# A change to a kernel

A Trainium2 kernel in Tile for eight cores. Each change is traced through the code before it is run; then its result is given, and at the end why.

## The inputs

From the reference program:

~~~python
D_MODEL = 2048
BATCH = 1
SEQ = 256
DEPTH = 1
CHUNK = 64
WINDOW = 128
WINDOW_CHUNKS = WINDOW // CHUNK
ATTN_WIDTH = D_MODEL // 2
ATTN_HEAD_DIM = 64
ATTN_HEADS = ATTN_WIDTH // ATTN_HEAD_DIM
ATTN_KV_HEADS = max(1, ATTN_HEADS // 8)
ATTN_KV_WIDTH = ATTN_KV_HEADS * ATTN_HEAD_DIM
RET_WIDTH = D_MODEL - ATTN_WIDTH
RET_HEADS = 4
RET_HEAD_DIM = RET_WIDTH // RET_HEADS
D_MIX = ATTN_WIDTH + RET_WIDTH
D_FF = ((8 * D_MODEL // 3 + 255) // 256) * 256
ROPE_BASE = 10000.0
EPS = 1e-6
IN_SPLITS = (ATTN_WIDTH, ATTN_KV_WIDTH, ATTN_KV_WIDTH, RET_WIDTH, RET_WIDTH, RET_WIDTH, RET_WIDTH)
D_IN = sum(IN_SPLITS)
kernel_name = 'hybrid_swa_sink_retention_macaron'
_drawn_inputs = setup_float32
def setup_float32(seed: int = 0) -> dict:
    key = jax.random.key(0)
    ks = jax.random.split(key, 16)
    def normal(k, shape, scale):
        return jax.random.normal(k, shape, jnp.float32) * scale
    return {
        'x': normal(ks[0], (BATCH, SEQ, D_MODEL), 1.0),
        'norm_ffn1_w': 1.0 + normal(ks[1], (DEPTH, D_MODEL), 0.02),
        'ffn1_w_gate': normal(ks[2], (DEPTH, D_MODEL, D_FF), D_MODEL ** -0.5),
        'ffn1_w_up': normal(ks[3], (DEPTH, D_MODEL, D_FF), D_MODEL ** -0.5),
        'ffn1_w_down': normal(ks[4], (DEPTH, D_FF, D_MODEL), D_FF ** -0.5),
        'norm_mix_w': 1.0 + normal(ks[5], (DEPTH, D_MODEL), 0.02),
        'w_in': normal(ks[6], (DEPTH, D_MODEL, D_IN), D_MODEL ** -0.5),
        'attn_sinks': normal(ks[7], (DEPTH, ATTN_HEADS), 1.0),
        'ret_gn_w': 1.0 + normal(ks[8], (DEPTH, RET_WIDTH), 0.02),
        'w_out': normal(ks[9], (DEPTH, D_MIX, D_MODEL), D_MIX ** -0.5),
        'norm_ffn2_w': 1.0 + normal(ks[10], (DEPTH, D_MODEL), 0.02),
        'ffn2_w_gate': normal(ks[11], (DEPTH, D_MODEL, D_FF), D_MODEL ** -0.5),
        'ffn2_w_up': normal(ks[12], (DEPTH, D_MODEL, D_FF), D_MODEL ** -0.5),
        'ffn2_w_down': normal(ks[13], (DEPTH, D_FF, D_MODEL), D_FF ** -0.5),
        'norm_final_w': 1.0 + normal(ks[14], (D_MODEL,), 0.02),
    }
def setup_float32(seed=0):
    import zlib
    import numpy as np
    out = dict(_drawn_inputs(seed))
    spreads = {}
    factors = {'norm_ffn1_w': 5.322,
     'norm_mix_w': 3.399,
     'attn_sinks': 171.817,
     'ret_gn_w': 64.432,
     'norm_ffn2_w': 32.869,
     'norm_final_w': 21.64}
    for name, (base, spread) in spreads.items():
        noise = np.random.default_rng([zlib.crc32(name.encode()), seed]).standard_normal(out[name].shape)
        drawn = base * np.exp(spread * noise) if base else spread * noise
        out[name] = __import__('jax').numpy.asarray(drawn.astype(out[name].dtype))
    for name, factor in factors.items():
        out[name] = (out[name] * factor).astype(out[name].dtype)
    return out
def setup_inputs():
    return {k: jnp.asarray(v).astype(jnp.bfloat16) for k, v in setup_float32(0).items()}
~~~

## The kernel

This version passes the check below.

~~~python
import numpy as np
import ml_dtypes
import concourse.bass as bass
import concourse.tile as tile
from concourse import mybir
from contextlib import ExitStack
BF = mybir.dt.bfloat16
F32 = mybir.dt.float32
ACTF = mybir.ActivationFunctionType
ALU = mybir.AluOpType
AX = mybir.AxisListType
ET = mybir.EngineType
GRP = [list(range(8))]
D = 2048
KT = 16
EPS = 1e-6
def input_shard_spec():
    c8 = ("core_a", "core_b", "hbm")
    return {
        "ffn1_w_gate": (None, None, c8),
        "ffn1_w_up": (None, None, c8),
        "ffn1_w_down": (None, c8, None),
        "ffn2_w_gate": (None, None, c8),
        "ffn2_w_up": (None, None, c8),
        "ffn2_w_down": (None, c8, None),
    }
def _tables():
    s = np.arange(256, dtype=np.float64)
    inv = 10000.0 ** (-np.arange(0, 256, 2, dtype=np.float64) / 256.0)
    ang = inv[:, None] * s[None, :]
    trig = np.stack([np.cos(ang), np.sin(ang)], axis=1).astype(np.float32)
    gam = 1.0 - 2.0 ** (-5.0 - np.arange(4, dtype=np.float64))
    m = np.arange(128)[:, None]
    n = np.arange(128)[None, :]
    dec = np.zeros((4, 128, 2, 128), np.float32)
    for h in range(4):
        dec[h, :, 0, :] = np.where(n >= m, gam[h] ** np.maximum(n - m, 0), 0.0) / 16.0
        dec[h, :, 1, :] = gam[h] ** (n + 128 - m) / 16.0
    i = np.arange(128)
    ident = np.eye(128, dtype=np.float32)
    same_p = (i[:, None] % 16 == i[None, :] % 16).astype(np.float32)
    sel = np.zeros((128, 2, 32), np.float32)
    for a in range(2):
        sel[:, a, :] = (i[:, None] % 16 + a * 16 == np.arange(32)[None, :])
    e8 = np.zeros((128, 2, 128), np.float32)
    e8[:8, 0] = (i[None, :] // 16 == np.arange(8)[:, None])
    e8[:8, 1] = (i[None, :] % 8 == np.arange(8)[:, None])
    small = np.concatenate([ident, sel.reshape(128, 64), e8.reshape(128, 256)], axis=1).astype(ml_dtypes.bfloat16)
    perm = (i[:, None] == (i[None, :] % 8) * 16 + i[None, :] // 8)
    same_q = (i[:, None] // 8 == i[None, :] // 8)
    sel16 = (i[:, None] % 16 == np.arange(16)[None, :])
    identf = np.eye(128)
    sums = np.concatenate([same_p, same_q, 2.0 * perm, identf, sel16], axis=1).astype(np.float32)
    return trig.reshape(128, 512), dec.reshape(4, 128, 256), sums, small
def kernel(tc, ins, outs):
    nc = tc.nc
    trig_np, dec_np, samep_np, small_np = _tables()
    trig_d = nc.inline_tensor(trig_np, name="trig_tab")
    dec_d = nc.inline_tensor(dec_np, name="dec_tab")
    samep_d = nc.inline_tensor(samep_np, name="samep_tab")
    small_d = nc.inline_tensor(small_np, name="small_tab")
    pid = nc.partition_id()
    with ExitStack() as es:
        cst = es.enter_context(tc.tile_pool(name="cst", bufs=1))
        wp = es.enter_context(tc.tile_pool(name="wp", bufs=1))
        act = es.enter_context(tc.tile_pool(name="act", bufs=1))
        wk = es.enter_context(tc.tile_pool(name="wk", bufs=3))
        ps = es.enter_context(tc.tile_pool(name="ps", bufs=1, space=bass.MemoryType.PSUM))
        NB = {"gu": 5, "dn": 2, "ex": 1}
        def bank(tag, dtype=F32, shape=(128, 512), name=None):
            return ps.tile(list(shape), dtype, name=name or tag, tag=tag, bufs=NB[tag])
        es.enter_context(tc.manual_schedule(engines={ET.PE, ET.DVE, ET.Activation, ET.Pool, ET.SP}))
        paced = []
        def wload(out, in_, pace=0, after=None):
            i = nc.sync.dma_start(out=out, in_=in_)
            if after is None and pace and len(paced) >= pace:
                after = paced[-pace]
            if after is not None:
                tc.add_manual_dep(i.ins, after.ins.name,
                                  mybir.DependencyInfo(mybir.DependencyClass.Sync, mybir.DependencyReason.DATA),
                                  reason="bounded weight queue")
            paced.append(i)
            return i
        x = ins["x"][0]
        small = cst.tile([128, 448], BF, name="small")
        xin = [wk.tile([128, D], BF, name=f"xin{h}", tag="big4", bufs=5) for h in range(2)]
        nw3s = {0: cst.tile([16, 128], BF, name="nw3"), 16: cst.tile([32, 128], BF, name="nw2")}
        nc.sync.dma_start(out=xin[0][:, 0:1024], in_=x[0:128, 0:1024])
        nc.scalar.dma_start(out=small[:], in_=small_d[:, :])
        nc.scalar.dma_start(out=nw3s[0][:], in_=ins["norm_ffn1_w"].rearrange("o (k p) -> (o k) p", p=128))
        nc.sync.dma_start(out=xin[0][:, 1024:2048], in_=x[0:128, 1024:2048])
        ident = small[:, 0:128]
        sel = small[:, 128:192].rearrange("p (a c) -> p a c", a=2)
        e8 = [small[0:8, 192:320], small[0:8, 320:448]]
        def gu_weights(pref, pace, hook=None):
            g = ins[pref + "_w_gate"][0].rearrange("(k p) c -> p k c", p=128)
            u = ins[pref + "_w_up"][0].rearrange("(k p) c -> p k c", p=128)
            slabs = []
            for s in range(8):
                t = wp.tile([128, 2, 2, 704], BF, name=f"wgu{s}", tag=f"wgu{s}")
                p = pace + 1 if pace and s >= 4 else pace
                wload(t[:, :, 0, :], g[:, 2 * s:2 * s + 2, :], p)
                wload(t[:, :, 1, :], u[:, 2 * s:2 * s + 2, :], p)
                slabs.append(t)
                if hook is not None:
                    hook(s)
            return slabs
        def dn_weights(pref, pace):
            dn = ins[pref + "_w_down"][0]
            wd = []
            wdt = wp.tile([128, 2, 512], BF, name="wdt", tag="wdt")
            for q in range(4):
                t = wp.tile([128, 5, 512], BF, name=f"wd{q}", tag=f"wd{q}")
                src = dn[0:640, q * 512:(q + 1) * 512].rearrange("(t p) c -> p t c", p=128)
                if pace:
                    wload(t[:, 0:3, :], src[:, 0:3, :], pace)
                    wload(t[:, 3:5, :], src[:, 3:5, :], pace)
                else:
                    wload(t[:], src, pace)
                wd.append(t)
                if q == 0:
                    for b in range(2):
                        wload(wdt[b * 64:b * 64 + 64, :, :], dn[640:704, :].rearrange("p (a b c) -> p a b c", b=2, c=512)[:, :, b, :], pace)
            return wd, wdt
        def hook1(s):
            if s == 0:
                for c in (0, 1024):
                    nc.sync.dma_start(out=xin[1][:, c:c + 1024], in_=x[128:256, c:c + 1024])
            if s == 1:
                for j, nm in enumerate(("norm_mix_w", "norm_ffn2_w")):
                    nc.sync.dma_start(out=nw3s[16][j * 16:16 + j * 16, :], in_=ins[nm].rearrange("o (k p) -> (o k) p", p=128))
        S1 = gu_weights("ffn1", 0, hook1)
        samep = cst.tile([128, 528], F32, name="samep")
        nc.sync.dma_start(out=samep[:], in_=samep_d[:, :])
        identf, sel16 = samep[:, 384:512], samep[:, 512:528]
        nws = cst.tile([8, 256], BF, name="nws")
        nc.sync.dma_start(out=nws[:], in_=ins["norm_final_w"].rearrange("(g c) -> g c", c=256))
        hd = pid // 2
        kv = pid // 4
        wd1, wdt1 = dn_weights("ffn1", 0)
        trig = cst.tile([128, 2, 256], F32, name="trig")
        nc.sync.dma_start(out=trig[:], in_=trig_d[:, :].rearrange("p (a s) -> p a s", a=2))
        dec = cst.tile([128, 2, 128], F32, name="dec")
        nc.sync.dma_start(out=dec[:], in_=dec_d[bass.ds(hd, 1), :, :].rearrange("o p (a s) -> (o p) a s", a=2))
        gnw = cst.tile([128, 128], BF, name="gnw")
        nc.sync.dma_start(out=gnw[:], in_=ins["ret_gn_w"][0, bass.ds(pid * 128, 128)].partition_broadcast(128))
        snk = cst.tile([128, 2], BF, name="snk")
        nc.sync.dma_start(out=snk[:], in_=ins["attn_sinks"][0, bass.ds(pid * 2, 2)].partition_broadcast(128))
        xo = [cst.tile([128, 256], BF, name=f"xo{h}") for h in range(2)]
        for h in range(2):
            nc.sync.dma_start(out=xo[h][:], in_=x[bass.ds(pid * 16 + h * 128, 16), :].rearrange("p (g c) -> g p c", c=256))
        win = wp.tile([128, KT, 1088], BF, name="win")
        wi = ins["w_in"][0].rearrange("(k p) c -> p k c", p=128)
        segs = [(128, 1280 + hd * 256, 256), (384, 2304 + hd * 256, 256), (768, 3328 + pid * 128, 128),
                (0, pid * 128, 128), (640, 1024 + kv * 64, 64), (896, 1152 + kv * 64, 64),
                (960, 4352 + pid * 128, 128)]
        for lo, src, n in segs:
            step = 4 if n > 64 else 8
            for kk in range(0, KT, step):
                wload(win[:, kk:kk + step, lo:lo + n], wi[:, kk:kk + step, bass.ds(src, n)], 4)
        wout = wp.tile([128, 2, D], BF, name="wout")
        for j in range(2):
            for c in range(0, D, 1024):
                wload(wout[:, j, c:c + 1024], ins["w_out"][0, bass.ds(pid * 128 + j * 1024, 128), c:c + 1024], 3)
        g2 = ins["ffn2_w_gate"][0].rearrange("(k p) c -> p k c", p=128)
        u2 = ins["ffn2_w_up"][0].rearrange("(k p) c -> p k c", p=128)
        S2 = []
        def load2(s, a, after=None):
            if a == 0:
                S2.append(wp.tile([128, 2, 2, 704], BF, name=f"wgu{s}", tag=f"wgu{s}"))
            wload(S2[s][:, :, a, :], (g2, u2)[a][:, 2 * s:2 * s + 2, :], 3, after)
        for i in range(3):
            load2(i // 2, i % 2)
        zer = cst.tile([128, 128], BF, name="zer")
        nc.vector.memset(zer[:], 0.0)
        ones = cst.tile([128, 128], F32, name="ones")
        nc.vector.memset(ones[:], 1.0)
        eighth = cst.tile([128, 128], F32, name="eighth")
        nc.vector.memset(eighth[:], 0.125)
        mhalf = cst.tile([128, 16], F32, name="mhalf")
        nc.vector.memset(mhalf[:], -0.5)
        onesb = cst.tile([128, 128], BF, name="onesb")
        nc.gpsimd.memset(onesb[:], 1.0)
        qind = cst.tile([128, 128], BF, name="qind")
        kmask = cst.tile([128, 128], BF, name="kmask")
        nc.gpsimd.memset(qind[:], 0.0)
        nc.gpsimd.memset(kmask[:], 0.0)
        nc.gpsimd.memset(qind[:, 0:64], 1.0)
        nc.gpsimd.memset(kmask[:, 64:128], -1e30)
        selq = cst.tile([128, 8, 128], BF, name="selq")
        nc.gpsimd.memset(selq[:], 0.0)
        for g in range(8):
            nc.gpsimd.tensor_copy(selq[:, g, g::8], small[:, 128:144])
        def rsqrt(out, v):
            nc.gpsimd.tensor_tensor(out=out, in0=v, in1=mhalf[:, 0:v.shape[1]], op=ALU.pow)
        rs_buf = [act.tile([128, D], BF, name=f"rs{h}") for h in range(2)]
        ag_buf = [act.tile([128, 8, 16, KT], BF, name=f"ag{h}") for h in range(2)]
        st_buf = [act.tile([128, 8, 6], F32, name=f"st{h}") for h in range(2)]
        rb_buf = [act.tile([128, 8, 16], F32, name=f"rb{h}") for h in range(2)]
        rf_buf = act.tile([128, 8], F32, name="rf")
        shared = [t[:] for t in rs_buf + ag_buf + st_buf + rb_buf + [rf_buf]]
        cc = es.enter_context(tc.collective(replica_groups=GRP, shared_outs=shared, sems=28))
        sems = list(cc.sems)
        def gather(dst, src, pattern, kind):
            sem = sems.pop()
            n = cc.remote_dma_broadcast_einops(dst, src, remote_sem=sem, **{kind: pattern})
            cc.wait_inc(sem, n, acquire=[dst])
        mm = nc.tensor.matmul
        aw = cst.tile([128, 1], F32, name="aw")
        nc.scalar.activation(aw[:], mhalf[:, 0:1], ACTF.Square)
        warm = bank("ex")
        for i in range(18):
            mm(warm[:, 0:128], lhsT=zer[:], rhs=zer[:], start=True, stop=True)
        w1t = cst.tile([128, 16], F32, name="w1t")
        w2t = cst.tile([128, 32], F32, name="w2t")
        def norm_cols(dst, a, b, tag="ex"):
            pnw = bank(tag, BF, (128, b - a), "pnw")
            nc.tensor.transpose(pnw[:], nw3s[a][:], ident[0:b - a, 0:b - a])
            nc.vector.tensor_copy(dst[:], pnw[:])
        warm = bank("ex")
        hT1 = [wk.tile([128, KT, 128], BF, name=f"hT1{h}", tag="big4", bufs=5) for h in range(2)]
        rbc = [cst.tile([128, 128], F32, name=f"rbc{h}") for h in range(2)]
        ssq = cst.tile([128, 2], F32, name="ssq1")
        def xpose_t(h, k4, tag):
            pt = bank(tag, BF, (128, 4, 128), "pt")
            for j in range(4):
                k = k4 * 4 + j
                nc.tensor.transpose(pt[:, j, :], xin[h][:, k * 128:(k + 1) * 128], ident)
            return pt
        def xpose_e(h, k4, pt):
            if k4 != 2:
                nc.vector.tensor_tensor(out=hT1[h][:, k4 * 4:k4 * 4 + 4, :], in0=pt[:],
                                        in1=w1t[:, k4 * 4:k4 * 4 + 4].unsqueeze(2).to_broadcast([128, 4, 128]), op=ALU.mult)
            else:
                for j in range(4):
                    k = k4 * 4 + j
                    nc.scalar.activation(hT1[h][:, k, :], pt[:, j, :], ACTF.Copy, scale=w1t[:, k:k + 1])
        def rms1_sq(h):
            junk = wk.tile([128, D], BF, name="junk", tag="big4", bufs=5)
            nc.scalar.activation(junk[:], xin[h][:], ACTF.Square, accum_out=ssq[:, h:h + 1])
        def rms1(h):
            v = wk.tile([128, 1], F32, name="v1")
            nc.vector.tensor_scalar(v[:], ssq[:, h:h + 1], 1.0 / D, EPS, ALU.mult, ALU.add)
            r = wk.tile([128, 1], F32, name="r1")
            rsqrt(r[:], v[:])
            dg = wk.tile([128, 128], F32, name="dg", tag="dg", bufs=2)
            nc.vector.tensor_scalar_mul(dg[:], ident, r[:])
            return dg
        def rms1_mm(h, dg):
            pr = bank("ex")
            mm(pr[:, 0:128], lhsT=ones[:], rhs=dg[:], start=True, stop=True)
            nc.scalar.copy(rbc[h][:], pr[:, 0:128])
        nwb = cst.tile([128, 2, 256], F32, name="nwb")
        def norm_w():
            pw = bank("ex")
            for j in range(2):
                mm(pw[:, j * 256:j * 256 + 256], lhsT=e8[j], rhs=nws[:], start=True, stop=True)
            nc.scalar.copy(nwb[:].rearrange("p j c -> p (j c)"), pw[:])
        def tail_copy(slabs, wgt, s):
            nc.vector.tensor_copy(wgt[:, 2 * s:2 * s + 2, :].rearrange("p k (a c) -> p k a c", a=2), slabs[s][:, :, :, 640:704])
        def pair_mm(pt, slabs, rhs, b, k, st, sp):
            t = slabs[k // 2]
            n = 2 if b < 2 else 1
            for j in range(n):
                c = (2 * b + j) * 128
                for gu in range(2):
                    o = (2 * j + gu) * 128
                    mm(pt[:, o:o + 128], lhsT=t[:, k % 2, gu, c:c + 128], rhs=rhs(k),
                       start=st and j == 0 and gu == 0, stop=sp and j == n - 1 and gu == 1)
        def tail_mm(pt, wgt, rhs, k, sp):
            mm(pt[:, 256:384], lhsT=wgt[:, k, :], rhs=rhs(k), start=False, stop=sp)
        def ev_scale(pt, b, rb):
            w = 512 if b < 2 else 384
            sc = wk.tile([128, 4, 128], F32, name="sc", tag="m1", bufs=3)
            nc.vector.tensor_tensor(out=sc[:, 0:w // 128, :], in0=pt[:, 0:w].rearrange("p (a t) -> p a t", t=128),
                                    in1=rb[:].unsqueeze(1).to_broadcast([128, w // 128, 128]), op=ALU.mult)
            return sc[:].rearrange("p a t -> p (a t)")
        def ev_silu(src, b):
            n = 2 if b < 2 else 1
            sg = wk.tile([128, 2, 128], F32, name="sg", tag="sg", bufs=3)
            v = src[:, 0:n * 256].rearrange("p (j g t) -> p j g t", g=2, t=128)
            nc.scalar.activation(sg[:, 0:n, :], v[:, :, 0, :], ACTF.Silu)
            r = [sg, v, None, None]
            if b == 2:
                s5 = wk.tile([64, 128], F32, name="s5", tag="s5", bufs=1)
                u5 = wk.tile([64, 128], F32, name="u5", tag="u5", bufs=1)
                nc.scalar.activation(s5[:], src[0:64, 256:384], ACTF.Silu)
                nc.scalar.copy(u5[:], src[64:128, 256:384])
                r[2:] = [s5, u5]
            return r
        def ev_mul(hid, b, r):
            n = 2 if b < 2 else 1
            sg, v, s5, u5 = r
            nc.vector.tensor_tensor(out=hid[:, 2 * b:2 * b + n, :], in0=sg[:, 0:n, :], in1=v[:, :, 1, :], op=ALU.mult)
            if b == 2:
                nc.vector.tensor_tensor(out=hid[0:64, 5, :], in0=s5[:], in1=u5[:], op=ALU.mult)
                nc.vector.tensor_tensor(out=hid[64:128, 5, :], in0=s5[:], in1=u5[:], op=ALU.mult)
        def gu_evac(pts, hid, bs, rb):
            pend = []
            for pt, b in zip(pts, bs):
                src = ev_scale(pt, b, rb) if rb is not None else pt[:]
                pend.append((b, ev_silu(src, b)))
                if len(pend) > 1:
                    ev_mul(hid, *pend.pop(0))
            for t in pend:
                ev_mul(hid, *t)
        class Down:
            def __init__(self, hid, wd, wdt, tags=("dn", "dn")):
                self.hid, self.wd, self.wdt, self.tags = hid, wd, wdt, tags
                self.send = wk.tile([128, D], BF, name="send", tag="big4", bufs=5)
                self.p = {}
            def main(self, q, t0, t1):
                if t0 == 0:
                    self.p[q] = bank(self.tags[q // 2])
                for t in range(t0, t1):
                    mm(self.p[q][:], lhsT=self.hid[:, t, :], rhs=self.wd[q][:, t, :], start=t == 0, stop=False)
            def tails(self, pair):
                for b in range(2):
                    q = pair * 2 + b
                    mm(self.p[q][:], lhsT=self.hid[b * 64:b * 64 + 64, 5, :], rhs=self.wdt[b * 64:b * 64 + 64, pair, :], start=False, stop=True)
                for b in range(2):
                    q = pair * 2 + b
                    o = self.send[:, q * 512:(q + 1) * 512]
                    if b == 0:
                        nc.vector.tensor_copy(o, self.p[q][:])
                    else:
                        nc.scalar.copy(o, self.p[q][:])
            def last_main(self, q):
                b = q % 2
                p = [bank(t) for t in ("ex", "dn")] if b else [bank("gu"), bank("gu")]
                for t in range(5):
                    for a in range(2):
                        mm(p[a][:, 0:256], lhsT=self.hid[:, t, :], rhs=self.wd[q][:, t, a * 256:a * 256 + 256], start=t == 0, stop=False)
                for a in range(2):
                    mm(p[a][:, 0:256], lhsT=self.hid[b * 64:b * 64 + 64, 5, :], rhs=self.wdt[b * 64:b * 64 + 64, 1, a * 256:a * 256 + 256], start=False, stop=True)
                o = q * 512
                nc.vector.tensor_copy(self.send[:, o:o + 256], p[0][:, 0:256])
                nc.scalar.copy(self.send[:, o + 256:o + 512], p[1][:, 0:256])
            def pair(self, pair):
                for b in range(2):
                    self.main(pair * 2 + b, 0, 5)
                self.tails(pair)
        xres = [xo[0], xo[1]]
        class Exch:
            def __init__(self, l, h, scale):
                self.l, self.h, self.scale = l, h, scale
                self.tag = "ex" if l == 0 and h == 0 else "dn"
            def send(self, snd, part, n=1024):
                a = part * n
                gather(rs_buf[self.h][:, a:a + n], snd[:, a:a + n], "R (S p) f -> S (R p) f", "rearrange")
            def resid_q(self):
                self.p = bank("gu")
                mm(self.p[:, 0:256], lhsT=samep[:, 256:384], rhs=xres[self.h][:], start=True, stop=False)
            def select_q(self, gs):
                for g in gs:
                    mm(self.p[:, 0:256], lhsT=selq[:, g, :], rhs=rs_buf[self.h][:, g * 256:(g + 1) * 256], start=False, stop=g == 7)
            def select(self, part):
                if part == 0:
                    self.p = bank("ex")
                for a in range(2):
                    for j in (2 * part, 2 * part + 1):
                        g = 2 * j + a
                        mm(self.p[32 * j:32 * j + 32, 0:256], lhsT=sel[:, a, :], rhs=rs_buf[self.h][:, g * 256:(g + 1) * 256],
                           start=a == 0, stop=a == 1)
                if part == 1:
                    self.resid()
            def resid(self):
                self.xn = xn = act.tile([128, 256], F32, name=f"xn{self.l}{self.h}", tag=f"xn{self.h}", bufs=2)
                nc.vector.scalar_tensor_tensor(out=xn[:], in0=self.p[:, 0:256], scalar=self.scale, in1=xres[self.h][:], op0=ALU.mult, op1=ALU.add)
                xres[self.h] = xn
                sq = wk.tile([128, 256], BF, name="sq", tag="sq", bufs=1)
                self.s = wk.tile([128, 1], F32, name="s")
                nc.scalar.activation(sq[:], xn[:], ACTF.Square, accum_out=self.s[:])
            def trans(self):
                p = bank("ex", F32, (128, 2, 128), "ptr")
                for j in range(2):
                    nc.tensor.transpose(p[:, j, :], self.xn[:, j * 128:(j + 1) * 128], identf)
                ho = wk.tile([128, 16, 8, 2], BF, name="ho", tag="ho", bufs=2)
                w = w2t[:, 16 * self.l:16 * self.l + 16].rearrange("p (g j) -> p j g", j=2)
                self.ho_i = nc.vector.tensor_tensor(out=ho[:].rearrange("p t g j -> p j g t"), in0=p[:].rearrange("p j (g t) -> p j g t", t=16),
                                                    in1=w.unsqueeze(3).to_broadcast([128, 2, 8, 16]), op=ALU.mult)
                gather(ag_buf[self.h][:].rearrange("p r t k -> p r (t k)"), ho[:].rearrange("p t g j -> p (t g j)"), "R p f -> S p R f", "repeat")
            def stats(self):
                p2 = bank(self.tag)
                mm(p2[:, 0:1], lhsT=samep[:, 0:128], rhs=self.s[:], start=True, stop=True)
                v = wk.tile([128, 1], F32, name="v")
                nc.vector.tensor_scalar(v[:], p2[:, 0:1], 1.0 / D, EPS, ALU.mult, ALU.add)
                r = wk.tile([128, 1], F32, name="r")
                rsqrt(r[:], v[:])
                self.ss = wk.tile([128, 16], F32, name="ss")
                nc.gpsimd.tensor_tensor(out=self.ss[:], in0=sel16, in1=r[:].to_broadcast([128, 16]), op=ALU.mult)
            def spread(self):
                p3 = bank(self.tag)
                mm(p3[:, 0:16], lhsT=eighth[:], rhs=self.ss[:], start=True, stop=True)
                r16 = wk.tile([128, 16], F32, name="r16")
                nc.scalar.copy(r16[:], p3[:, 0:16])
                gather(rb_buf[self.h][:], r16[:], "R p f -> S p R f", "repeat")
            def fstats(self):
                p2 = bank("ex")
                mm(p2[:, 0:1], lhsT=samep[:, self.h * 128:(self.h + 1) * 128], rhs=self.s[:], start=True, stop=True)
                v = wk.tile([128, 1], F32, name="v")
                nc.vector.tensor_scalar(v[:], p2[:, 0:1], 1.0 / D, EPS, ALU.mult, ALU.add)
                self.r = wk.tile([128, 1], F32, name="r")
                rsqrt(self.r[:], v[:])
            def finish_a(self):
                hn = wk.tile([128, 256], BF, name="hn", tag="hn", bufs=1)
                nc.vector.scalar_tensor_tensor(out=hn[:], in0=self.xn[:], scalar=self.r[:], in1=nwb[:, 0, :], op0=ALU.mult, op1=ALU.mult)
                gather(ag_buf[0][:].rearrange("p r t k -> p r (t k)"), hn[:], "R p f -> S p R f", "repeat")
            def store_a(self):
                for g in range(8):
                    nc.sync.dma_start(
                        out=outs[0][0, 0:128, g * 256:(g + 1) * 256].rearrange("(r p) c -> p r c", p=16),
                        in_=ag_buf[0][g * 16:(g + 1) * 16, :, :, :].rearrange("p r t k -> p r (t k)"))
            def finish_b(self):
                hn = wk.tile([128, 256], BF, name="hn", tag="hn", bufs=1)
                sq = wk.tile([128, 256], BF, name="sq", tag="sq", bufs=1)
                self.s = wk.tile([128, 1], F32, name="s")
                nc.vector.scalar_tensor_tensor(out=hn[:], in0=self.p[:, 0:256], scalar=0.5, in1=nwb[:, 1, :], op0=ALU.mult, op1=ALU.mult)
                nc.scalar.activation(sq[:], self.p[:, 0:256], ACTF.Square, scale=0.5, accum_out=self.s[:])
                gather(ag_buf[1][:].rearrange("p r t k -> p r (t k)"), hn[:], "R p f -> S p R f", "repeat")
                self.fstats()
                gather(rf_buf[:], self.r[:], "R p f -> S p (R f)", "repeat")
            def store_b(self):
                yo = wk.tile([128, 8, 256], BF, name="yo", tag="big4", bufs=5)
                for r in range(8):
                    src = ag_buf[1][:, r, :, :].rearrange("p t k -> p (t k)")
                    if r in (2, 5):
                        nc.scalar.activation(yo[:, r, :], src, ACTF.Copy, scale=rf_buf[:, r:r + 1])
                    else:
                        nc.vector.tensor_scalar_mul(yo[:, r, :], src, rf_buf[:, r:r + 1])
                    if r in (1, 4, 7):
                        r0 = r - 2 if r > 1 else 0
                        nc.sync.dma_start(
                            out=outs[0][0, 128 + r0 * 16:128 + (r + 1) * 16, :].rearrange("(r p) (g c) -> (p g) r c", p=16, c=256),
                            in_=yo[:, r0:r + 1, :])
        def hrhs(h):
            v = ag_buf[h][:].rearrange("p r t k -> p (r t) k")
            return lambda k: v[:, :, k]
        rhs1 = [lambda k, h=h: hT1[h][:, k, :] for h in range(2)]
        wgt1 = wp.tile([128, KT, 128], BF, name="wgt", tag="wgt")
        pts = [xpose_t(0, k4, "dn" if k4 < 2 else "gu") for k4 in range(4)]
        for i in range(8):
            mm(warm[:, 0:128], lhsT=zer[:], rhs=zer[:], start=True, stop=True)
        norm_cols(w1t, 0, 16)
        for k4 in range(4):
            xpose_e(0, k4, pts[k4])
        warm = bank("ex")
        for i in range(16):
            mm(warm[:, 0:128], lhsT=zer[:], rhs=zer[:], start=True, stop=True)
        pA = [bank("gu") for _ in range(3)]
        pB = None
        hidA = wk.tile([128, 6, 128], BF, name="hid", tag="hid", bufs=2)
        hidB = wk.tile([128, 6, 128], BF, name="hid", tag="hid", bufs=2)
        kb = 0
        def b01(k):
            for b in range(2):
                pair_mm(pB[b], S1, rhs1[1], b, k, k == 0, k == KT - 1)
        nfill = (2, 1, 2, 1, 2, 1, 1, 1)
        for s in range(8):
            if s >= 1:
                tail_copy(S1, wgt1, s - 1)
            for k in (2 * s, 2 * s + 1):
                for b in range(3):
                    pair_mm(pA[b], S1, rhs1[0], b, k, k == 0, False if b == 2 else k == KT - 1)
            if s == 0:
                for k4 in range(3):
                    xpose_e(1, k4, xpose_t(1, k4, "dn" if k4 < 2 else "ex"))
                pB = [bank("gu") for _ in range(2)]
            if s >= 1:
                for k in (2 * s - 2, 2 * s - 1):
                    tail_mm(pA[2], wgt1, rhs1[0], k, False)
            if s == 2:
                dgA = rms1(0)
                rms1_sq(1)
            if s == 4:
                rms1_mm(0, dgA)
                dgB = rms1(1)
            if s == 6:
                rms1_mm(1, dgB)
                norm_cols(w2t, 16, 48, "dn")
            for _ in range(nfill[s]):
                b01(kb)
                kb += 1
            if s == 0:
                xpose_e(1, 3, xpose_t(1, 3, "dn"))
                rms1_sq(0)
        tail_copy(S1, wgt1, 7)
        b01(kb)
        kb += 1
        for k in (14, 15):
            tail_mm(pA[2], wgt1, rhs1[0], k, k == 15)
        gu_evac(pA, hidA, range(3), rbc[0])
        while kb < KT:
            b01(kb)
            kb += 1
        gu_evac(pB, hidB, range(2), rbc[1])
        dA = Down(hidA, wd1, wdt1)
        eA, eB = Exch(0, 0, 0.5), Exch(0, 1, 0.5)
        dA.pair(0)
        eA.send(dA.send, 0)
        pB2 = bank("gu")
        def b2(k):
            pair_mm(pB2, S1, rhs1[1], 2, k, k == 0, False)
            tail_mm(pB2, wgt1, rhs1[1], k, k == KT - 1)
        for k in range(0, 6):
            b2(k)
        dA.pair(1)
        eA.send(dA.send, 1)
        for k in range(6, KT):
            b2(k)
        gu_evac([pB2], hidB, [2], rbc[1])
        dB = Down(hidB, wd1, wdt1, ("dn", "gu"))
        dB.main(0, 0, 4)
        eA.select(0)
        dB.main(1, 0, 4)
        eA.select(1)
        dB.main(2, 0, 2)
        eA.trans()
        dB.main(2, 2, 4)
        dB.main(0, 4, 5)
        dB.main(1, 4, 5)
        dB.tails(0)
        eB.send(dB.send, 0)
        eA.stats()
        dB.main(3, 0, 4)
        dB.main(2, 4, 5)
        dB.main(3, 4, 5)
        eA.spread()
        dB.tails(1)
        eB.send(dB.send, 1)
        hm = [hrhs(0), hrhs(1)]
        rbv = [rb_buf[h][:].rearrange("p r t -> p (r t)") for h in range(2)]
        kc = act.tile([128, 256], BF, name="kc")
        vr = act.tile([128, 64], BF, name="vr")
        snk8 = cst.tile([128, 2], BF, name="snk8")
        class Mix:
            def __init__(self, h):
                self.h, self.nb = h, h + 1
            def rqk(self, j, k0=0, k1=KT):
                h = self.h
                if j == 0 and k0 == 0:
                    self.pb = bank("gu")
                c = 128 + 128 * j
                for k in range(k0, k1):
                    mm(self.pb[:, j * 128:(j + 1) * 128], lhsT=win[:, k, c:c + 128], rhs=hm[h](k), start=k == 0, stop=k == KT - 1)
            def tgs(self):
                h = self.h
                self.tg = tg = wk.tile([128, 2, 128], F32, name="tg", tag="tg", bufs=2)
                nc.vector.tensor_tensor(out=tg[:], in0=trig[:, :, h * 128:(h + 1) * 128], in1=rbv[h].unsqueeze(1).to_broadcast([128, 2, 128]), op=ALU.mult)
            def rot1(self):
                h = self.h
                rot = self.rot = act.tile([128, 4, 128], BF, name=f"rot{h}")
                self.m1 = m1 = wk.tile([128, 4, 128], F32, name="m1", tag="m1", bufs=3)
                self.m2 = m2 = wk.tile([128, 4, 128], F32, name="m2", tag="m2", bufs=2)
                pbv = self.pb[:].rearrange("p (a t) -> p a t", t=128)
                tg = self.tg
                cs = tg[:, 0, :].unsqueeze(1).to_broadcast([128, 4, 128])
                sn = tg[:, 1, :].unsqueeze(1).to_broadcast([128, 4, 128])
                nc.vector.tensor_tensor(out=m1[:], in0=pbv, in1=cs, op=ALU.mult)
                self.pbv, self.sn = pbv, sn
            def rot2(self):
                m1, m2, rot = self.m1, self.m2, self.rot
                nc.vector.tensor_tensor(out=m2[:], in0=self.pbv, in1=self.sn, op=ALU.mult)
            def rot3(self):
                m1, m2, rot = self.m1, self.m2, self.rot
                nc.vector.tensor_tensor(out=rot[:, 0::2, :], in0=m1[:, 0::2, :], in1=m2[:, 1::2, :], op=ALU.subtract)
                nc.vector.tensor_tensor(out=rot[:, 1::2, :], in0=m2[:, 0::2, :], in1=m1[:, 1::2, :], op=ALU.add)
            def rcol(self):
                h = self.h
                prc = bank("dn")
                mm(prc[:, 0:1], lhsT=rbv[h][0:1, :], rhs=ones[0:1, 0:1], start=True, stop=True)
                self.rc = rc = wk.tile([128, 2], F32, name="rc")
                nc.vector.tensor_copy(rc[:, 0:1], prc[:, 0:1])
                nc.vector.tensor_scalar_mul(rc[:, 1:2], prc[:, 0:1], 0.5)
            def vgr(self, k0=0, k1=KT):
                h = self.h
                if k0 == 0:
                    self.pc = bank("gu")
                for k in range(k0, k1):
                    mm(self.pc[:, 0:128], lhsT=hm[h](k), rhs=win[:, k, 768:896], start=k == 0, stop=k == KT - 1)
            def vr_evac(self):
                h = self.h
                self.vt = act.tile([128, 128], BF, name=f"vt{h}")
                nc.scalar.activation(self.vt[:], self.pc[:, 0:128], ACTF.Copy, scale=self.rc[:, 0:1])
            def vga(self):
                h = self.h
                self.pg = bank("gu")
                for k in range(KT):
                    mm(self.pg[:, 0:64], lhsT=hm[h](k), rhs=win[:, k, 896:960], start=k == 0, stop=k == KT - 1)
            def va_evac(self):
                h = self.h
                self.va = act.tile([128, 64], BF, name=f"va{h}")
                nc.scalar.activation(self.va[:], self.pg[:, 0:64], ACTF.Copy, scale=self.rc[:, 0:1])
                src = self.va[64:128, :] if h == 0 else self.va[0:64, :]
                nc.gpsimd.tensor_copy(vr[h * 64:h * 64 + 64, :], src)
            def vgg(self, k0=0, k1=KT):
                h = self.h
                if k0 == 0:
                    self.pg = bank("gu")
                for k in range(k0, k1):
                    mm(self.pg[:, 64:192], lhsT=hm[h](k), rhs=win[:, k, 960:1088], start=k == 0, stop=k == KT - 1)
            def vgg_evac(self):
                h, pg, rc = self.h, self.pg, self.rc
                th = wk.tile([128, 128], F32, name="th", tag="th", bufs=1)
                nc.scalar.activation(th[:], pg[:, 64:192], ACTF.Tanh, scale=rc[:, 1:2])
                sl = wk.tile([128, 128], F32, name="sl", tag="sl", bufs=1)
                nc.vector.scalar_tensor_tensor(out=sl[:], in0=th[:], scalar=1.0, in1=pg[:, 64:192], op0=ALU.add, op1=ALU.mult)
                self.gg = act.tile([128, 128], F32, name=f"gg{h}")
                nc.vector.scalar_tensor_tensor(out=self.gg[:], in0=sl[:], scalar=rc[:, 1:2], in1=gnw[:], op0=ALU.mult, op1=ALU.mult)
            def qk0(self):
                h = self.h
                pa = self.pa = bank("gu")
                for k in range(KT):
                    mm(pa[:, 0:128], lhsT=win[:, k, 0:128], rhs=hm[h](k), start=k == 0, stop=k == KT - 1)
            def qk1(self):
                h, pa = self.h, self.pa
                for k in range(KT):
                    mm(pa[:, 128:256], lhsT=win[:, k, 640:768], rhs=hm[h](k), start=k == 0, stop=k == KT - 1)
                self.qT = act.tile([128, 128], BF, name=f"qT{h}")
                nc.vector.tensor_tensor(out=self.qT[:], in0=pa[:, 0:128], in1=rbv[h], op=ALU.mult)
                nc.vector.tensor_tensor(out=kc[:, h * 128:(h + 1) * 128], in0=pa[:, 128:256], in1=rbv[h], op=ALU.mult)
            def ret_s(self):
                h, nb = self.h, self.nb
                pS = bank("gu")
                self.blocks = [(h, 0)] if h == 0 else [(1, 0), (0, 1)]
                for i, (kh, db) in enumerate(self.blocks):
                    for j in range(2):
                        mm(pS[:, i * 128:(i + 1) * 128], lhsT=M[kh].rot[:, 2 + j, :], rhs=self.rot[:, j, :], start=j == 0, stop=j == 1)
                self.pT = act.tile([128, 2, 128], BF, name=f"pT{h}")
                nc.vector.tensor_tensor(out=self.pT[:, 0:nb, :], in0=pS[:, 0:nb * 128].rearrange("p (a t) -> p a t", t=128), in1=dec[:, 0:nb, :], op=ALU.mult)
            def ret_o(self):
                h, nb = self.h, self.nb
                pR = bank("gu")
                for i, (kh, db) in enumerate(self.blocks):
                    mm(pR[:, 0:128], lhsT=self.pT[:, i, :], rhs=M[kh].vt[:], start=i == 0, stop=i == nb - 1)
                stt = act.tile([128, 6], F32, name=f"stt{h}")
                if True:
                    nc.vector.bn_stats(stt[:], pR[:, 0:128])
                    gather(st_buf[h][:], stt[:], "R p f -> S p R f", "repeat")
                self.ro = act.tile([128, 128], F32, name=f"ro{h}")
                nc.scalar.copy(self.ro[:], pR[:, 0:128])
            def logits(self):
                h = self.h
                self.pL = [bank("gu"), bank("gu")]
                for hh in range(2):
                    pr = slice(hh * 64, hh * 64 + 64)
                    p1 = slice(hh * 64, hh * 64 + 1)
                    pL = self.pL[hh]
                    if h == 0:
                        mm(pL[:, 0:128], lhsT=self.qT[pr, :], rhs=kc[pr, 0:128], start=True, stop=False)
                        mm(pL[:, 0:128], lhsT=qind[p1, :], rhs=kmask[p1, :], start=False, stop=False)
                    else:
                        for c in range(2):
                            mm(pL[c * 64:c * 64 + 64, 0:128], lhsT=self.qT[pr, c * 64:c * 64 + 64], rhs=kc[pr, 64 + c * 64:192 + c * 64], start=True, stop=False)
                    mm(pL[:, 128:129], lhsT=onesb[p1, :], rhs=snk8[p1, hh:hh + 1], start=False, stop=True)
            def sm1(self):
                mx = wk.tile([128, 2], F32, name="mx")
                for hh in range(2):
                    nc.vector.tensor_reduce(out=mx[:, hh:hh + 1], in_=self.pL[hh][:, 0:129], axis=AX.X, op=ALU.max)
                nm = wk.tile([128, 2], F32, name="nm")
                nc.vector.tensor_scalar_mul(nm[:], mx[:], -0.125)
                self.pe = wk.tile([128, 2, 132], F32, name="pe", tag="pe", bufs=2)
                self.sm = wk.tile([128, 2], F32, name="sm")
                for hh in range(2):
                    nc.scalar.activation(self.pe[:, hh, 0:129], self.pL[hh][:, 0:129], ACTF.Exp, bias=nm[:, hh:hh + 1], scale=0.125, accum_out=self.sm[:, hh:hh + 1])
            def sm2(self):
                rd = wk.tile([128, 2], F32, name="rd")
                nc.vector.reciprocal(rd[:], self.sm[:])
                self.pn = wk.tile([128, 2, 128], BF, name="pn", tag="pn", bufs=2)
                for hh in range(2):
                    nc.vector.tensor_scalar_mul(self.pn[:, hh, :], self.pe[:, hh, 0:128], rd[:, hh:hh + 1])
            def att_x(self):
                pX = bank("gu", BF, (128, 2, 128), "pX")
                for hh in range(2):
                    nc.tensor.transpose(pX[:, hh, :], self.pn[:, hh, :], ident)
                self.pXs = wk.tile([128, 2, 128], BF, name="pXs", tag="pXs", bufs=2)
                nc.vector.tensor_copy(self.pXs[:], pX[:])
            def att_o(self):
                pO = bank("gu")
                for hh in range(2):
                    o = pO[hh * 64:(hh + 1) * 64, :]
                    if self.h == 0:
                        mm(o[:, 0:128], lhsT=self.va[:], rhs=self.pXs[:, hh, :], start=True, stop=True)
                    else:
                        mm(o[:, 0:64], lhsT=vr[:], rhs=self.pXs[:, hh, 0:64], start=True, stop=True)
                        mm(o[:, 64:128], lhsT=self.va[:], rhs=self.pXs[:, hh, 64:128], start=True, stop=True)
                self.ao = act.tile([128, 128], BF, name=f"ao{self.h}")
                nc.scalar.copy(self.ao[:], pO[:, 0:128])
            def gn1(self):
                h = self.h
                self.mv = mv = wk.tile([128, 2], F32, name="mv")
                nc.vector.bn_aggr(mv[:], st_buf[h][:, bass.ds(hd * 2, 2), :].rearrange("p a b -> p (a b)"))
                ve = wk.tile([128, 1], F32, name="ve")
                nc.vector.tensor_scalar(ve[:], mv[:, 1:2], EPS, None, ALU.add)
                self.rg = wk.tile([128, 1], F32, name="rg")
                rsqrt(self.rg[:], ve[:])
            def gn2(self):
                mv, rg = self.mv, self.rg
                cn = wk.tile([128, 128], F32, name="cn", tag="cn", bufs=1)
                nc.vector.tensor_scalar(cn[:], self.ro[:], mv[:, 0:1], rg[:], ALU.subtract, ALU.mult)
                self.rt = wk.tile([128, 128], BF, name="rt", tag="rt", bufs=2)
                nc.vector.tensor_tensor(out=self.rt[:], in0=cn[:], in1=self.gg[:], op=ALU.mult)
            def ret_t(self):
                pY = bank("gu", BF, (128, 128), "pY")
                nc.tensor.transpose(pY[:], self.rt[:], ident)
                self.rT = act.tile([128, 128], BF, name=f"rT{self.h}")
                nc.scalar.copy(self.rT[:], pY[:])
            def outproj(self, e):
                send = wk.tile([128, D], BF, name="send", tag="big4", bufs=5)
                p = [bank("dn"), bank("dn"), bank("gu"), bank("gu")]
                for q in range(4):
                    mm(p[q][:], lhsT=self.ao[:], rhs=wout[:, 0, q * 512:(q + 1) * 512], start=True, stop=False)
                    mm(p[q][:], lhsT=self.rT[:], rhs=wout[:, 1, q * 512:(q + 1) * 512], start=False, stop=True)
                    if q % 2 == 0:
                        nc.vector.tensor_copy(send[:, q * 512:(q + 1) * 512], p[q][:])
                    else:
                        self.out_i = nc.scalar.copy(send[:, q * 512:(q + 1) * 512], p[q][:])
                        e.send(send, q // 2)
        nc.vector.tensor_scalar_mul(snk8[:], snk[:], 8.0)
        M = [Mix(0), Mix(1)]
        A, B = M
        fA, fB = Exch(1, 0, 1.0), Exch(1, 1, 1.0)
        nc.scalar.activation(aw[:], mhalf[:, 0:1], ACTF.Exp)
        A.rqk(0)
        A.rqk(1)
        eB.select(0)
        A.rqk(2)
        A.tgs()
        A.rqk(3)
        A.rot1()
        A.vgr()
        eB.select(1)
        A.rot2()
        for kk in range(0, KT, 8):
            nc.scalar.copy(win[:, kk:kk + 8, 704:768], win[:, kk:kk + 8, 640:704])
        A.rcol()
        A.qk0()
        eB.trans()
        A.rot3()
        A.vr_evac()
        A.qk1()
        eB.stats()
        A.ret_s()
        A.vga()
        A.va_evac()
        A.logits()
        A.sm1()
        A.ret_o()
        A.vgg()
        A.sm2()
        eB.spread()
        A.vgg_evac()
        B.rqk(0)
        A.att_x()
        A.gn1()
        A.gn2()
        B.rqk(1)
        A.att_o()
        A.ret_t()
        B.rqk(2, 0, 6)
        B.tgs()
        B.rcol()
        A.outproj(fA)
        load2(1, 1, A.out_i)
        B.rqk(2, 6, KT)
        B.rqk(3)
        B.rot1()
        B.rot2()
        fA.select(0)
        B.vgr()
        fA.select(1)
        B.rot3()
        B.vr_evac()
        B.vga()
        B.va_evac()
        fA.trans()
        for i in range(4, 16):
            load2(i // 2, i % 2, fA.ho_i if i == 4 else None)
        wd2, wdt2 = dn_weights("ffn2", 3)
        B.ret_s()
        B.qk0()
        B.qk1()
        B.ret_o()
        B.logits()
        fA.stats()
        B.vgg()
        B.sm1()
        B.vgg_evac()
        B.sm2()
        B.gn1()
        B.gn2()
        wgt2 = wp.tile([128, KT, 128], BF, name="wgt", tag="wgt")
        rhs2 = [hrhs(0), hrhs(1)]
        gA, gB = Exch(2, 0, 0.5), Exch(2, 1, 0.5)
        hid2 = [wk.tile([128, 6, 128], BF, name="hid", tag="hid", bufs=2) for _ in range(2)]
        pA = [bank("gu") for _ in range(3)]
        for s in range(8):
            if s == 1:
                fA.spread()
                B.att_x()
                B.ret_t()
            if s == 2:
                B.att_o()
            if s == 3:
                B.outproj(fB)
            for k in (2 * s, 2 * s + 1):
                for b in range(3):
                    pair_mm(pA[b], S2, rhs2[0], b, k, k == 0, False if b == 2 else k == KT - 1)
            if s >= 1:
                tail_copy(S2, wgt2, s - 1)
                for k in (2 * s - 2, 2 * s - 1):
                    tail_mm(pA[2], wgt2, rhs2[0], k, False)
            if s == 5:
                fB.select(0)
                fB.select(1)
            if s == 6:
                fB.trans()
                fB.stats()
            if s == 7:
                fB.spread()
        tail_copy(S2, wgt2, 7)
        for k in (14, 15):
            tail_mm(pA[2], wgt2, rhs2[0], k, k == 15)
        gu_evac(pA, hid2[0], range(3), rbv[0])
        def gu_bank(h, b):
            pt = bank("gu")
            for k in range(KT):
                pair_mm(pt, S2, rhs2[h], b, k, k == 0, k == KT - 1 and b < 2)
                if b == 2:
                    tail_mm(pt, wgt2, rhs2[h], k, k == KT - 1)
            gu_evac([pt], hid2[h], [b], rbv[h])
        dA2 = Down(hid2[0], wd2, wdt2)
        gu_bank(1, 0)
        dA2.pair(0)
        gA.send(dA2.send, 0)
        norm_w()
        gu_bank(1, 1)
        dA2.pair(1)
        gA.send(dA2.send, 1)
        pB2 = bank("gu")
        for k in range(KT):
            pair_mm(pB2, S2, rhs2[1], 2, k, k == 0, False)
            tail_mm(pB2, wgt2, rhs2[1], k, k == KT - 1)
            if k == 6:
                gA.select(0)
            if k == 9:
                gA.select(1)
            if k == 13:
                gA.fstats()
        gA.finish_a()
        gu_evac([pB2], hid2[1], [2], rbv[1])
        gA.store_a()
        dB2 = Down(hid2[1], wd2, wdt2, ("dn", "gu"))
        dB2.main(0, 0, 4)
        dB2.main(1, 0, 4)
        gB.resid_q()
        dB2.main(0, 4, 5)
        dB2.main(1, 4, 5)
        dB2.tails(0)
        gB.send(dB2.send, 0)
        for q in (2, 3):
            dB2.last_main(q)
            gB.send(dB2.send, q, 512)
        gB.select_q(range(0, 4))
        gB.select_q((4, 5))
        gB.select_q((6, 7))
        gB.finish_b()
        gB.store_b()
~~~

## The check

Each version is built for the chip and then run in the instruction-level simulator with its race detector on. The run must end, and the outputs must be finite and agree with the reference within bounds. A version can fail by a data race, a semaphore race, a deadlock, NaN or inf, wrong values, a read of memory that it has not written, or a refusal by the build. The simulator fills memory that was never written with NaN and refuses most reads of bytes that still belong to an earlier tile. Tile gives a tile its slot at its first write; tiles of one tag take their slots in the order in which the code first writes them, while other ready work may be reordered; a deadlock over slots is found when the kernel is built.

## Change 1, to the kernel above

~~~diff
--- before.py
+++ after.py
@@ -169,7 +169,7 @@
             if a == 0:
                 S2.append(wp.tile([128, 2, 2, 704], BF, name=f"wgu{s}", tag=f"wgu{s}"))
             wload(S2[s][:, :, a, :], (g2, u2)[a][:, 2 * s:2 * s + 2, :], 3, after)
-        for i in range(3):
+        for i in range(4):
             load2(i // 2, i % 2)
         zer = cst.tile([128, 128], BF, name="zer")
         nc.vector.memset(zer[:], 0.0)
@@ -705,11 +705,14 @@
                 nc.tensor.transpose(pY[:], self.rt[:], ident)
                 self.rT = act.tile([128, 128], BF, name=f"rT{self.h}")
                 nc.scalar.copy(self.rT[:], pY[:])
+            def out_ao(self):
+                self.po = [bank("dn"), bank("dn"), bank("gu"), bank("gu")]
+                for q in range(4):
+                    mm(self.po[q][:], lhsT=self.ao[:], rhs=wout[:, 0, q * 512:(q + 1) * 512], start=True, stop=False)
             def outproj(self, e):
                 send = wk.tile([128, D], BF, name="send", tag="big4", bufs=5)
-                p = [bank("dn"), bank("dn"), bank("gu"), bank("gu")]
+                p = self.po
                 for q in range(4):
-                    mm(p[q][:], lhsT=self.ao[:], rhs=wout[:, 0, q * 512:(q + 1) * 512], start=True, stop=False)
                     mm(p[q][:], lhsT=self.rT[:], rhs=wout[:, 1, q * 512:(q + 1) * 512], start=False, stop=True)
                     if q % 2 == 0:
                         nc.vector.tensor_copy(send[:, q * 512:(q + 1) * 512], p[q][:])
@@ -754,29 +757,44 @@
         A.att_x()
         A.gn1()
         A.gn2()
-        B.rqk(1)
+        B.rqk(1, 0, 8)
         A.att_o()
+        B.rqk(1, 8, KT)
+        A.out_ao()
         A.ret_t()
+        B.rcol()
+        B.tgs()
         B.rqk(2, 0, 6)
-        B.tgs()
-        B.rcol()
         A.outproj(fA)
-        load2(1, 1, A.out_i)
+        for i in (4, 5):
+            load2(i // 2, i % 2, A.out_i if i == 4 else None)
         B.rqk(2, 6, KT)
         B.rqk(3)
         B.rot1()
         B.rot2()
         fA.select(0)
-        B.vgr()
+        B.vgr(0, 10)
         fA.select(1)
+        B.vgr(10, KT)
+        fA.trans()
         B.rot3()
         B.vr_evac()
+        for i in range(6, 16):
+            load2(i // 2, i % 2, fA.ho_i if i == 6 else None)
+        wd2, wdt2 = [], wp.tile([128, 2, 512], BF, name="wdt", tag="wdt")
+        def load_wd2(q, after=None):
+            dn = ins["ffn2_w_down"][0]
+            t = wp.tile([128, 5, 512], BF, name=f"wd{q}", tag=f"wd{q}")
+            src = dn[0:640, q * 512:(q + 1) * 512].rearrange("(t p) c -> p t c", p=128)
+            wload(t[:, 0:3, :], src[:, 0:3, :], 3, after)
+            wload(t[:, 3:5, :], src[:, 3:5, :], 3)
+            wd2.append(t)
+            if q == 0:
+                for b in range(2):
+                    wload(wdt2[b * 64:b * 64 + 64, :, :], dn[640:704, :].rearrange("p (a b c) -> p a b c", b=2, c=512)[:, :, b, :], 3)
+        load_wd2(0)
         B.vga()
         B.va_evac()
-        fA.trans()
-        for i in range(4, 16):
-            load2(i // 2, i % 2, fA.ho_i if i == 4 else None)
-        wd2, wdt2 = dn_weights("ffn2", 3)
         B.ret_s()
         B.qk0()
         B.qk1()
@@ -797,11 +815,13 @@
         for s in range(8):
             if s == 1:
                 fA.spread()
+            if s == 2:
                 B.att_x()
+            if s == 3:
                 B.ret_t()
-            if s == 2:
                 B.att_o()
-            if s == 3:
+            if s == 4:
+                B.out_ao()
                 B.outproj(fB)
             for k in (2 * s, 2 * s + 1):
                 for b in range(3):
@@ -810,17 +830,18 @@
                 tail_copy(S2, wgt2, s - 1)
                 for k in (2 * s - 2, 2 * s - 1):
                     tail_mm(pA[2], wgt2, rhs2[0], k, False)
-            if s == 5:
+            if s == 6:
                 fB.select(0)
                 fB.select(1)
-            if s == 6:
+            if s == 7:
                 fB.trans()
                 fB.stats()
-            if s == 7:
-                fB.spread()
+                for q in range(1, 4):
+                    load_wd2(q, fB.ho_i if q == 1 else None)
         tail_copy(S2, wgt2, 7)
         for k in (14, 15):
             tail_mm(pA[2], wgt2, rhs2[0], k, k == 15)
+        fB.spread()
         gu_evac(pA, hid2[0], range(3), rbv[0])
         def gu_bank(h, b):
             pt = bank("gu")
~~~

### Trace

1. Hunks in order.
 - The early ffn2 load goes from 3 to 4 `load2` calls: slab `wgu1`, half a=1, SP queue.
 - `outproj` is split: `out_ao` takes `self.po` (two `dn`, two `gu` banks) and issues the four `ao` matmuls; `outproj` issues the `rT` matmuls, the evacuations and the sends.
 - First half: `B.rqk(1)` is cut at k=8 around `A.att_o`; `A.out_ao()` comes before `A.ret_t()`; `B.rcol()` and `B.tgs()` come before `B.rqk(2, 0, 6)`; `A.outproj` follows.
 - Loads 4 and 5 hang on `A.out_i`; `B.vgr` is cut at 10; `fA.trans()` moves up; loads 6 to 15 hang on `fA.ho_i`; `load_wd2(0)` replaces part of `dn_weights`.
 - The s-loop moves `att_x`, `ret_t`, `att_o`, `out_ao`, `outproj`, the selects, `fB.trans`, `fB.stats` and `fB.spread` later, and loads wd 1 to 3 at s == 7.

2. Early load. `load2(1, 1)` writes `S2[1][:, :, 1, :]`, a tile created at a=0 by i=2. Its slot, tag `wgu1`, held S1's slab 1, whose readers are the ffn1 matmuls and `tail_copy`, all earlier in the code and already waited for by i=2. Nothing changes in ownership. Closed.

3. The split of `B.rqk(1)`. With j=1, the guard `if j == 0 and k0 == 0` takes no new bank. Trips 0 to 7 write `pb[:, 128:256]` with start at k=0; `A.att_o` writes another `gu` bank; trips 8 to 15 continue with start false. The Trainium skill's PSUM page says a first matmul clears the written-bits of its whole bank on the quadrants it writes, so the question is whether a start lands in `pb` between. `att_o` and `out_ao` start in other banks, and j=0 was complete. Closed.

4. The split of `outproj`, arithmetic. For each q, `mm(self.po[q][:], ... start=True, stop=False)` is followed later by the `rT` matmul with start false, stop true, into the same bank. 512 fp32 fill one bank. The sum is the same as before, provided the four banks stay held from `out_ao` to the evacuation. That makes the matmuls issued between the two the next thing to test.

5. `gu` between `A.out_ao` and `A.outproj`. Live: `B.pb` (1), `po[2]` and `po[3]` (2), `A.ret_t`'s `pY` (1): four of five. `att_o`'s `pO` is freed by `nc.scalar.copy(self.ao[:], pO[:, 0:128])`, which `out_ao` needs anyway as its operand. `B.rqk(2, 0, 6)` stays in `pb`. Enough slots.

6. `dn` between the same two calls. `NB = {"gu": 5, "dn": 2, "ex": 1}` gives two slots. Users in code order: `A.rcol`'s `prc`; `eB.stats`'s `p2` (tag `dn`, since l=0, h=1); `eB.spread`'s `p3`; then `po[0]` and `po[1]` in `out_ao`. The three earlier ones are freed by `tensor_copy`/`tensor_scalar_mul`, `tensor_scalar` and `nc.scalar.copy`, all coded earlier. So after `out_ao`, slots 0 and 1 both belong to `po`, first written there.
 Next comes `B.rcol()`: `prc = bank("dn")` and `mm(prc[:, 0:1], lhsT=rbv[h][0:1, :], ...)`. That is a third `dn` tile. Its first write needs `po[0]` or `po[1]` released.

7. When is `po[0]` released? A release depends on all accessors of the tile. Those of `po[0]` are the `ao` matmul, the `rT` matmul and `nc.vector.tensor_copy(send[...], p[q][:])`; the last two are in `A.outproj(fA)`, which the code places after `B.rcol`. `po[1]` likewise ends with the ScalarE copy there.
 So PE must run `B.rcol`'s matmul, which waits for a bank freed only by an evacuation that waits for an `rT` matmul coming later on PE.

8. Could PE take the `rT` matmuls ahead of `rcol`'s matmul? They do not depend on `rcol` by data, and the `rT` matmul into `po[0]` is not a first write. But the kernel opens `tc.manual_schedule(engines={ET.PE, ET.DVE, ET.Activation, ET.Pool, ET.SP})`, naming PE, and the whole code interleaves matmuls by hand on that footing. For instance `Exch` picks `"ex"` for `eA` exactly where `dB` holds both `dn` banks across `eA.stats()` and `eA.spread()`. With PE in code order the cycle is: `rcol` mm, slot of `po`, `outproj` evacuation, `rT` mm, behind `rcol` mm. In the code before the change `B.rcol` stood before the banks of `outproj` were taken, and its `prc` was freed by DVE copies that need nothing from `outproj`. The cycle is new, and it does not depend on timing.

9. The same test for half B. At s == 4 `B.out_ao()` is followed at once by `B.outproj(fB)`, with no `dn` user between. `gu` there: `pA` holds 3 and `po` takes 2, five in all; `pX`, `pY` and `pO` are freed by earlier copies. `fB.stats` and `fB.spread` use `dn` after the evacuations; `dA2` takes `dn` later still. No cycle.

10. Remaining places.
 - `fA.trans` takes `ex` after `fA.select(1)`, whose `resid` reads `self.p` and frees it; `xn` is written before the transposes.
 - `B.rc` is written by `rcol` before `vr_evac` reads it; `tg` is written by `tgs` before `rot1`.
 - `load_wd2(0)` fills `wd0` and both halves of `wdt2`; `wd2[1..3]` are appended at s == 7, before `dA2.main(1, ...)` reads them. All four wd tags' old readers are ffn1's `Down`, finished long before.
 - `fB.ho_i` exists at s == 7, since `fB.trans()` runs just before. `fB.spread` gathers `rb_buf[1]` before `gu_bank(1, 0)` reads `rbv[1]`.
 - The number of `gather` calls is unchanged, so the 28 semaphores suffice.

11. Weighing. One fault stands: `B.rcol` asks for a third `dn` bank while `A.out_ao` holds both, and both are freed only by later work on the same in-order PE stream. It is met when slots are assigned, before any value is computed. The only doubt is whether the schedule may lift the `rT` matmuls past `rcol`, which the manual schedule on PE argues against. The forecast is a slot deadlock, found as the kernel is built.

Verdict before the run: it deadlocks (chance of passing: 4 in 100).

### Result

The version deadlocked.

~~~text
concourse.bass_interp.DeadlockException: Deadlock detected!
Tile dn_1232 (needed by I-1233, InstMatmult from kernel.py::571) is waiting for a slot of tag 'dn' (without tag= or offset=, a tile's tag is its name) of pool 'ps' (bufs=2); all of that tag's slots are held by dn_1220, dn_1221.
If the tiles on a line above must be live at the same time, raise bufs= for their tag or give some of them another tag.
Core 0, ins I-1235, InstTensorCopy from kernel.py::573 deadlocked waiting for instruction I-1233, InstMatmult from kernel.py::571 to complete in instruction I-1235
Core 0, ins I-1236, InstTensorScalarPtr from kernel.py::574 deadlocked waiting for instruction I-1235, InstTensorCopy from kernel.py::573 to start in instruction I-1236
Core 0, ins I-1238, InstTensorTensor from kernel.py::549 deadlocked waiting for instruction I-1236, InstTensorScalarPtr from kernel.py::574 to start in instruction I-1238
Core 0, ins I-1239, InstMatmult from kernel.py::545 deadlocked waiting for instruction I-1233, InstMatmult from kernel.py::571 to start in instruction I-1239
Core 0, ins I-1240, InstMatmult from kernel.py::545 deadlocked waiting for instruction I-1239, InstMatmult from kernel.py::545 to start in instruction I-1240
Core 0, ins I-1241, InstMatmult from kernel.py::545 deadlocked waiting for instruction I-1240, InstMatmult from kernel.py::545 to start in instruction I-1241
Core 0, ins I-1246, InstMatmult from kernel.py::716 deadlocked waiting for instruction I-1244, Ins
~~~

## Trying a fix

Steps 6 and 7 found it: dn_1232 is the `prc` of `B.rcol()`, needed by matmul I-1233, while dn_1220 and dn_1221 are `po[0]` and `po[1]` from `A.out_ao()`. `B.rcol()` must precede `A.out_ao()`; the split of `outproj` stays.

~~~diff
--- before.py
+++ after.py
@@ -761,7 +761,7 @@
         A.att_o()
         B.rqk(1, 8, KT)
+        B.rcol()
         A.out_ao()
         A.ret_t()
-        B.rcol()
         B.tgs()
         B.rqk(2, 0, 6)
~~~

`prc` is now freed by two DVE copies before `po[0]` and `po[1]` need both `dn` slots. Its operand `rb_buf[1]` comes from `eB.spread()`, coded earlier on every core, so no cross-core cycle arises. `gu` peaks at five in both halves, no tile or gather is added, and `ho_i` exists wherever a load names it. The remaining risk is a fault hidden in the moved loads or exchanges; recounting them shows none. Chance of passing: 90 in 100.

The patched version passed the check.

The run confirms that `B.rcol()` before `A.out_ao()` cures the fault; the patched version was not run on a chip. "`gu` peaks at five in both halves" is off for half A: `pb`, two `po` and `pY` make four between `A.out_ao()` and `A.outproj(fA)`, as step 5 counts. Given up is the overlap of the `ao` matmuls with the wait for `rb_buf[1]`. That `B.rcol()` "must precede" `A.out_ao()` is too strict: by the code, after `A.outproj(fA)` and before `B.vr_evac()` would also do.

## Why change 1 failed

A slot of a tag is free again only after the last use of the tile in it, and under `tc.manual_schedule` with `ET.PE` named, PE keeps code order. The first rule shows in the message's slot line, the second in its chain of waiting matmuls. Before the change `B.rcol()` stood before `outproj` took any `dn` bank, and that protected it.

On a chip. The build stops while the instructions are being ordered, so no program exists and nothing reaches a chip.

The trace in hindsight. The forecast was right; steps 6 to 8 decided it.

Two side statements in the trace are false by the code, though neither changes the forecast. Step 2 says that the readers of S1's slab 1 are all earlier in the code than `load2(1, 1)`. The early `load2` calls stand before the ffn1 matmuls, and it is the slot release, already needed by i=2, that makes the load wait for them. Step 8's example says that `dB` holds both `dn` banks across `eA.stats()` and `eA.spread()`. `dB.tails(0)` evacuates those banks before `eA.stats()`, and q = 2 and 3 use `gu`.

Step 8 inferred PE order from `manual_schedule` and the hand interleaving, and step 11 left a doubt whether the `rT` matmuls could be lifted past `rcol`. The message settles that, since the later `rqk` matmuls wait behind that of `rcol`.

Step 9's clearing of half B is supported: the patched version keeps those lines unchanged and passes.

To carry over. When a change splits a function so that its PSUM banks stay held across other calls under a manual schedule, count the tag's slots at every call placed between the first write and the evacuation, including small one-column matmuls that borrow a bank of the same tag.
